# A change to a kernel

A Trainium2 kernel in Tile for eight cores. Each change is traced through the code before it is run; then its result is given, and at the end why.

## The inputs

From the reference program:

~~~python
D_MODEL = 1024
BATCH = 1
SEQ = 1024
DEPTH = 1
CONV_W = D_MODEL
CONV_K = 3
M_HEADS = 8
M_V = D_MODEL
M_DV = M_V // M_HEADS
M_DK = M_DV // 2
M_QK = M_HEADS * M_DK
QK_CONV_K = 4
CHUNK = 64
P_HEADS = 8
N_KEYS = 128
N_EXPERTS = N_KEYS * N_KEYS
P_TOPK = 16
P_DQ = 256
P_DKH = P_DQ // 2
P_BLOCK = 128
EPS = 1e-6
_IN_SIZES = (CONV_W, CONV_W, CONV_W, M_QK, M_QK, M_V, M_V, M_HEADS, M_HEADS, D_MODEL, D_MODEL)
IN_WIDTH = sum(_IN_SIZES)
SPLIT_IDX = tuple(int(s) for s in np.cumsum(_IN_SIZES)[:-1])
kernel_name = "hybrid_conv_mlstm_peer_block"
_drawn_inputs = setup_float32
def setup_float32(seed: int = 0) -> dict:
    key = jax.random.key(0)
    ks = jax.random.split(key, 24)
    L, D = DEPTH, D_MODEL
    def nrm(k, shape, scale):
        return jax.random.normal(k, shape, jnp.float32) * scale
    return {
        "x": nrm(ks[0], (BATCH, SEQ, D), 1.0),
        "c": nrm(ks[1], (BATCH, D), 1.0),
        "w_ada": nrm(ks[2], (L, D, 6 * D), 0.2 * D ** -0.5),
        "b_ada": nrm(ks[3], (L, 6 * D), 0.02),
        "norm1_pre": 1.0 + nrm(ks[4], (L, D), 0.05),
        "norm1_post": 1.0 + nrm(ks[5], (L, D), 0.05),
        "w_in": nrm(ks[6], (L, D, IN_WIDTH), D ** -0.5),
        "conv_a_w": nrm(ks[7], (L, CONV_K, CONV_W), CONV_K ** -0.5),
        "conv_qk_w": nrm(ks[8], (L, QK_CONV_K, 2 * M_QK), QK_CONV_K ** -0.5),
        "b_igate": nrm(ks[9], (L, M_HEADS), 0.1),
        "b_fgate": jnp.linspace(3.0, 6.0, M_HEADS, dtype=jnp.float32)[None, :] + nrm(ks[10], (L, M_HEADS), 0.1),
        "mh_norm_w": 1.0 + nrm(ks[11], (L, M_V), 0.05),
        "w_branch_a": nrm(ks[12], (L, CONV_W, D), CONV_W ** -0.5),
        "w_branch_m": nrm(ks[13], (L, M_V, D), M_V ** -0.5),
        "w_out": nrm(ks[14], (L, D, D), D ** -0.5),
        "norm2_pre": 1.0 + nrm(ks[15], (L, D), 0.05),
        "norm2_post": 1.0 + nrm(ks[16], (L, D), 0.05),
        "peer_wq": nrm(ks[17], (L, D, P_HEADS * P_DQ), D ** -0.5),
        "peer_subkeys": nrm(ks[18], (L, P_HEADS, 2, N_KEYS, P_DKH), P_DKH ** -0.5),
        "peer_u": nrm(ks[19], (L, N_EXPERTS, D), D ** -0.5),
        "peer_v": nrm(ks[20], (L, N_EXPERTS, D), D ** -0.5),
    }
def setup_float32(seed=0):
    import zlib
    import numpy as np
    out = dict(_drawn_inputs(seed))
    spreads = {}
    factors = {'norm1_pre': 3.208,
     'norm1_post': 4.194,
     'b_igate': 200.0,
     'mh_norm_w': 7.074,
     'norm2_post': 8.0}
    for name, (base, spread) in spreads.items():
        noise = np.random.default_rng([zlib.crc32(name.encode()), seed]).standard_normal(out[name].shape)
        drawn = base * np.exp(spread * noise) if base else spread * noise
        out[name] = __import__('jax').numpy.asarray(drawn.astype(out[name].dtype))
    for name, factor in factors.items():
        out[name] = (out[name] * factor).astype(out[name].dtype)
    return out
def setup_inputs():
    return {k: jnp.asarray(v).astype(jnp.bfloat16) for k, v in setup_float32(0).items()}
~~~

## The kernel

This version passes the check below. Parts that the changes do not touch are left out, as marked.

~~~python
import math
import concourse.bass as bass
import concourse.tile as tile
from concourse import mybir
from concourse.kernels.custom_comms.mesh import tile_mesh_allgather_device, tile_mesh_alltoall_device
AL = mybir.AluOpType
AF = mybir.ActivationFunctionType
F32 = mybir.dt.float32
F32R = mybir.dt.float32r
F16 = mybir.dt.float16
BF = mybir.dt.bfloat16
I32 = mybir.dt.int32
AX = mybir.AxisListType
RG = [list(range(8))]
KB = 1024
EPS = 1e-6
LN32 = math.log(32.0)
CORES = ("core_a", "core_b", "hbm")
def input_shard_spec():
    return {
        "peer_u": (None, CORES, None),
        "peer_v": (None, CORES, None),
        "w_ada": (None, CORES, None),
    }
def dbg(name, ap):
    pass
def kernel(tc, ins, outs):
    nc = tc.nc
    pid = nc.partition_id()
    V, S, G, PE = nc.vector, nc.scalar, nc.gpsimd, nc.tensor
    with tc.sbuf_pool(name="big", bufs=1) as big, tc.psum_pool(name="ps", bufs=4) as ps:
        uid = [0]
        def T(shape, dtype, off, name):
            return big.tile(shape, dtype, name=name, offset=int(off))
        def PB(tag, dtype=F32, width=None):
            uid[0] += 1
            return ps.tile([128, width or (2048 // mybir.dt.size(dtype))], dtype, name=f"ps{uid[0]}", tag=tag)
        HIT = [(T([128, 8, n, 128], F16, 2 * k0 * KB, f"HI{k0}"), k0) for k0, n in ((0, 2), (2, 2), (4, 4))]
        LOT = [(T([128, 8, 4, 128], F16, (16 + 2 * k0) * KB, f"LO{k0}"), k0) for k0 in (0, 4)]
        def kt_of(tiles, k):
            t_, k0 = [p for p in tiles if p[1] <= k][-1]
            return t_[:, :, k - k0, :]
        WADA = T([128, 16, 128], BF, 64 * KB, "WADA")
        WADB = T([128, 32, 128], BF, 56 * KB, "WADB")
        WA = T([128, 8, 1024], BF, 80 * KB, "WA")
        WM = T([128, 8, 1024], BF, 96 * KB, "WM")
        WO = T([128, 8, 1024], BF, 112 * KB, "WO")
        WIN = T([128, 8, 1040], BF, 128 * KB, "WIN")
        SMALL = 176.5 * KB
        cur = [SMALL]
        def A(shape, dtype, name):
            n = 1
            for s in shape[1:]:
                n *= s
            b = (n * mybir.dt.size(dtype) + 31) // 32 * 32
            t = T(shape, dtype, cur[0], name)
            cur[0] += b
            assert cur[0] <= 207.5 * KB, (name, cur[0] / KB)
            return t
        p1 = [144.5 * KB]
        def P1(shape, dtype, name):
            n = 1
            for s in shape[1:]:
                n *= s
            b = (n * mybir.dt.size(dtype) + 31) // 32 * 32
            t = T(shape, dtype, p1[0], name)
            p1[0] += b
            assert p1[0] <= SMALL, (name, p1[0] / KB)
            return t
        rows = A([128, 128], BF, "rows")
        G.memset(rows[:], 0.0)
        vec = lambda n, w: ins[n][0].rearrange("(a b) -> a b", b=w)
        rows2 = A([128, 128], BF, "rows2")
        G.memset(rows2[:], 0.0)
        rows3 = A([128, 128], BF, "rows3")
        G.memset(rows3[:], 0.0)
        XO = T([128, 1024], BF, 76 * KB, "XO")
        cb = A([128, 1], BF, "cb")
        WIF = A([128, 8, 16], BF, "WIF")
        gb = A([128, 2], BF, "gb")
        wada_r = ins["w_ada"][0].rearrange("p (j n) -> p j n", n=128)
        def ld(**kw):
            return tc.keep_in_program_order(nc.sync.dma_start(**kw))
        def queue_behind(ins_, other):
            tc.add_manual_dep(ins_.ins, other.ins.name,
                              mybir.DependencyInfo(mybir.DependencyClass.NoSync, mybir.DependencyReason.DATA),
                              reason="issue order")
        def lnexp():
            return tc.keep_in_program_order(S.preload_act_table_set("natural_log_exp_and_others"))
        ld(out=cb[:], in_=ins["c"][:, bass.ds(pid * 128, 128)].rearrange("o p -> p o"))
        ld(out=XO[:], in_=ins["x"][0][bass.ds(pid * 128, 128), :])
        ld(out=WADA[:], in_=wada_r[:, 0:16, :])
        ld(out=rows[56:64, :], in_=vec("norm1_pre", 128))
        ld(out=rows[8:56, :], in_=vec("b_ada", 128))
        wr = ins["w_in"][0].rearrange("(k p) n -> p k n", p=128)
        def win(dst, src, w):
            ld(out=WIN[:, :, dst : dst + w], in_=wr[:, :, bass.ds(src, w)])
        def after(dst, src):
            return V.tensor_copy(dst, src)
        win(0, pid * 64 + 3072, 64)
        win(64, pid * 64 + 3584, 64)
        wsq = lambda n: ins[n][0].rearrange("(k p) n -> p k n", p=128)
        identf = A([128, 128], F32, "identf")
        G.memset(identf[:], 1.0)
        G.affine_select(out=identf[:], in_=identf[:], pattern=[[-1, 128]], base=0, channel_multiplier=1,
                        compare_op=AL.is_equal, fill=0.0)
# ... lines 107 to 109 left out
        triu_c = G.affine_select(out=triuf[:], in_=onesf[:], pattern=[[1, 128]], base=0, channel_multiplier=-1,
                        compare_op=AL.is_ge, fill=0.0)
        queue_behind(G.dma_start(out=rows2[91:95, 0:64], in_=ins["conv_qk_w"][0][:, bass.ds(pid * 64, 64)]), triu_c)
        queue_behind(G.dma_start(out=rows2[91:95, 64:128], in_=ins["conv_qk_w"][0][:, bass.ds(pid * 64 + 512, 64)]), triu_c)
        queue_behind(G.dma_start(out=rows2[88:91, :], in_=ins["conv_a_w"][0][:, bass.ds(pid * 128, 128)]), triu_c)
        queue_behind(G.dma_start(out=gb[:, 0:1], in_=ins["b_igate"][:, bass.ds(pid, 1)].to_broadcast([128, 1])), triu_c)
        queue_behind(G.dma_start(out=gb[:, 1:2], in_=ins["b_fgate"][:, bass.ds(pid, 1)].to_broadcast([128, 1])), triu_c)
        identb = A([128, 128], BF, "identb")
        cst_b = V.tensor_copy(identb[:], identf[:])
        identh = A([128, 128], F16, "identh")
        cst_h = V.tensor_copy(identh[:], identf[:])
        triuh = A([128, 128], F16, "triuh")
        V.tensor_copy(triuh[:], triuf[:])
        onesh = A([128, 128], F16, "onesh")
        V.memset(onesh[:], 1.0)
        onesr = A([128, 128], F32R, "onesr")
# ... lines 126 to 138 left out
        cpc = V.tensor_copy(cc_[:], cb[:])
        queue_behind(cpc, cst_b)
        queue_behind(cpc, cst_h)
        se = A([128, 1], F32, "se")
        se_exp = S.activation(out=se[:], in_=cc_[:], func=AF.Exp, scale=-1.0)
        V.tensor_scalar(out=se[:], in0=se[:], scalar1=1.0, scalar2=None, op0=AL.add)
        V.reciprocal(se[:], se[:])
        V.tensor_mul(out=se[:], in0=se[:], in1=cc_[:])
        sil = A([128, 2], F16, "sil")
        V.tensor_copy(sil[:, 0:1], se[:])
        V.tensor_tensor(out=sil[:, 1:2], in0=se[:], in1=sil[:, 0:1], op=AL.subtract)
        def ada_part(W, n, name):
            pa = PB("a")
            for j in range(n):
                PE.matmul(pa[:, 2 * j : 2 * j + 2], lhsT=W[:, j, :], rhs=sil[:], start=True, stop=True)
            mine = A([128, n], F32, name + "m")
            red = V.tensor_reduce(out=mine[:], in_=pa[:, 0 : 2 * n].rearrange("p (j two) -> p j two", two=2), axis=AX.X, op=AL.add)
            every = A([128, 8, n], F32, name + "e")
            tile_mesh_allgather_device(tc, every[:], mine[:], "R p f -> S p R f", replica_groups=RG)
            out = A([128, n], F32, name)
            return (mine, red), out, lambda: V.tensor_reduce(out=out[:], in_=every[:].rearrange("p r n -> p n r"), axis=AX.X, op=AL.add)
        (ada1m, ada1_red), ada1, ada1_sum = ada_part(WADA, 16, "ada1")
        after(WIN[0:1, 0, 128:129], ada1m[0:1, 0:1])
        win(128, pid * 128 + 4096, 128)
        ld(out=WIF[:], in_=wr[:, :, 6144:6160])
# ... lines 164 to 166 left out
        rsx = A([128, 1], F32, "rsx")
        queue_behind(S.activation(out=sqj[:], in_=XO[:], func=AF.Square, accum_out=ssx[:]), se_exp)
        S.activation(out=rsx[:], in_=ssx[:], func=AF.Ln, scale=1.0 / 1024, bias=eps_c)
        S.activation(out=rsx[:], in_=rsx[:], func=AF.Exp, scale=-0.5)
        dg = A([128, 128], F32, "dg")
        dgi = V.tensor_scalar(out=dg[:], in0=identf[:], scalar1=rsx[:, 0:1], scalar2=None, op0=AL.mult)
        queue_behind(ada1_red, dgi)
        pr = PB("a")
        PE.matmul(pr[:, 0:128], lhsT=onesf[:], rhs=dg[:], start=True, stop=True)
        rst = A([128, 128], F32, "rst")
        S.copy(rst[:], pr[:, 0:128])
        pxo = PB("b", BF)
        for k in range(8):
            PE.transpose(pxo[:, k * 128 : (k + 1) * 128], XO[:, k * 128 : (k + 1) * 128], identb[:])
        xn = T([128, 8, 128], F32, 80 * KB, "xn")
        V.tensor_tensor(out=xn[:], in0=pxo[:].rearrange("p (a b) -> p a b", a=8), in1=rst[:].unsqueeze(1).to_broadcast([128, 8, 128]), op=AL.mult)
        xoT = A([128, 8, 128], BF, "xoT")
        pt = PB("a", BF)
        tr_rows = PE.transpose(pt[:, 0:128], rows[:], identb[:])
        fw = T([128, 512], F32R, 12*KB, "fw")
        V.tensor_copy(fw[:], XO[:, 0:512])
        wb = T([128, 128], F32R, 14*KB, "wb")
        V.tensor_copy(wb[:], identb[:])
        pw = PB("b")
        for _ in range(13):
            queue_behind(PE.matmul(pw[:], lhsT=wb[:], rhs=fw[:, 0:512], start=True, stop=True), tr_rows); PE.matmul(pw[:, 0:130], lhsT=wb[:], rhs=fw[:, 0:130], start=True, stop=True); PE.matmul(pw[:, 0:256], lhsT=wb[:], rhs=fw[:, 0:256], start=True, stop=True)
        cols = A([128, 96], F32, "cols")
        V.tensor_copy(cols[:], pt[:, 0:96])
        mods = A([128, 4, 8], F32, "mods")
        A1, G1, A2, G2 = (mods[:, j, :] for j in range(4))
        bias2 = A([128, 2, 8], F32, "bias2")
        B1, B2 = bias2[:, 0, :], bias2[:, 1, :]
        tmpa = A([128, 8], F32, "tmpa")
        V.tensor_tensor(out=B1, in0=ada1[:, 0:8], in1=cols[:, 8:16], op=AL.add)
        V.tensor_tensor(out=tmpa[:], in0=ada1[:, 8:16], in1=cols[:, 16:24], op=AL.add)
        V.scalar_tensor_tensor(out=A1, in0=tmpa[:], scalar=1.0, in1=cols[:, 56:64], op0=AL.add, op1=AL.mult)
        h32 = T([128, 8, 128], F32R, 84 * KB, "h32")
        HL = [T([128, n, 128], F16, (88 + k0 / 4) * KB, f"HL{k0}") for k0, n in ((0, 2), (2, 2), (4, 4))]
        hl = lambda k: HL[min(k // 2, 2)][:, k if k < 2 else k - 2 if k < 4 else k - 4, :]
        HL2 = [T([128, 4, 128], F16, (90 + j) * KB, f"HL2{j}") for j in range(2)]
        def affine(eng, out, k):
            if eng is S:
                S.activation(out=out, in_=xn[:, k, :], func=AF.Identity, scale=A1[:, k : k + 1], bias=B1[:, k : k + 1])
            else:
                return eng.tensor_scalar(out=out, in0=xn[:, k, :], scalar1=A1[:, k : k + 1], scalar2=B1[:, k : k + 1],
                                         op0=AL.mult, op1=AL.add)
        last_h32 = None
        for k in range(8):
            r_ = affine(S if k in (1, 3, 6) else V, hl(k), k)
        gate = after(WIN[0:1, 0, 656:657], HL[2][0:1, 0, 0:1])
        win(656, pid * 128, 128)
        for k in range(8):
            r_ = affine(S if k in (2, 5, 7) else V, h32[:, k, :], k)
            if k not in (2, 5, 7):
                queue_behind(r_, gate)
                last_h32 = r_
        tc.keep_in_program_order(S.copy(xoT[:], pxo[:].rearrange("p (a b) -> p a b", a=8)))
        pidv = V.partition_id()
        for j in range(2):
            wif = V.tensor_copy(WIN[:, :, 256 + j : 257 + j], WIF[:, :, bass.ds(pidv + 8 * j, 1)])
            queue_behind(wif, last_h32)
        for src, k0 in zip(HL, (0, 2, 4)):
            n = 4 if k0 == 4 else 2
            V.tensor_tensor(out=HL2[k0 // 4][:, k0 % 4 : k0 % 4 + n, :], in0=h32[:, k0 : k0 + n, :], in1=src[:], op=AL.subtract)
        flat = lambda t: t[:].rearrange("p r k t -> p r (k t)")
        gath = [(flat(dst), src[:].rearrange("p k t -> p (k t)")) for src, (dst, _) in zip(HL + HL2, HIT + LOT)]
        with tc.collective(replica_groups=RG, shared_outs=[o for o, _ in gath], sems=5) as cc:
            incs = [cc.remote_dma_broadcast_einops(o, i_, remote_sem=cc.sems[n], repeat="R p f -> S p R f")
                    for n, (o, i_) in enumerate(gath)]
            for n, (o, _) in enumerate(gath):
                cc.wait_inc(cc.sems[n], incs[n], acquire=[o])
        def half(dst, name, n, src=None):
            for j in range(n):
                w = 8 // n
                if src is not None:
                    after(dst[0:1, j * w, 0:1], src)
                ld(out=dst[:, j * w : (j + 1) * w, :], in_=wsq(name)[:, j * w : (j + 1) * w, :])
        after(WIN[0:1, 0, 272:273], HL2[1][0:1, 0, 0:1])
        for dst, src in ((272, pid * 128 + 5120), (784, pid * 128 + 2048), (912, pid * 128 + 1024)):
            win(dst, src, 128)
        def proj(col, w, two, tag, hook=None):
            res = [PB(tag), PB(tag)]
            passes = [(src, k) for src in ((HIT, LOT) if two else (HIT,)) for k in range(8)]
            for n, (src, k) in enumerate(passes):
                for hh in range(2):
                    PE.matmul(res[hh][0:w, :], lhsT=WIN[:, k, col : col + w], rhs=kt_of(src, k)[:, 4 * hh : 4 * hh + 4, :],
                              start=(n == 0), stop=(n == len(passes) - 1))
                if hook is not None and n == 1:
                    hook()
            return res
        off_uq = p1[0]
        uq = P1([128, 1040], F16, "uq")
        V.memset(uq[:, 0:3], 0.0)
        vt = P1([128, 8, 128], F16, "vt")
        ifs = A([128, 8, 2], F32, "ifs")
        pqk = [PB("a") for _ in range(2)]
        pv = [PB("b") for _ in range(4)]
        for ks in ((0, 1), (2, 3), (4, 5, 6, 7)):
            for k in ks:
                for hh in range(2):
                    tc.keep_in_program_order(PE.matmul(pqk[hh][:], lhsT=WIN[:, k, 0:128], rhs=kt_of(HIT, k)[:, 4 * hh : 4 * hh + 4, :],
                                                       start=(k == 0), stop=(k == 7)))
            for g in range(4):
                for j in range(2):
                    for k in ks:
                        tc.keep_in_program_order(PE.matmul(pv[g][:, j * 130 : j * 130 + 130], lhsT=kt_of(HIT, k)[:, g * 2 + j, :],
                                                           rhs=WIN[:, k, 128:258], start=(k == 0 and j == 0),
                                                           stop=(k == 7 and j == 1)))
            if ks[0] == 2:
                pt2 = PB("a", BF)
                PE.transpose(pt2[:, 0:128], rows2[:], identb[:])
                cols2 = A([128, 96], F32, "cols2")
                cols2_c = V.tensor_copy(cols2[:], pt2[:, 0:96])
        for hh in range(2):
            S.copy(uq[:, 3 + hh * 512 : 3 + (hh + 1) * 512], pqk[hh][:])
        for g in range(4):
            pvv = pv[g][:, 0:260].rearrange("p (j c) -> p j c", j=2)
            S.copy(vt[:, 2 * g : 2 * g + 2, :], pvv[:, :, 0:128])
            V.tensor_copy(ifs[:, 2 * g : 2 * g + 2, :], pvv[:, :, 128:130])
        gbf = A([128, 2], F32, "gbf")
        queue_behind(V.tensor_copy(gbf[:], gb[:]), cols2_c)
        gt = A([128, 8, 8], F32, "gt")
        ip, fp, t0, t1, lf, lx, acl = (gt[:, j, :] for j in range(7))
        V.tensor_copy(ip, ifs[:, :, 0])
        V.tensor_copy(fp, ifs[:, :, 1])
        V.tensor_scalar(out=ip, in0=ip, scalar1=gbf[:, 0:1], scalar2=None, op0=AL.add)
        V.tensor_scalar(out=fp, in0=fp, scalar1=gbf[:, 1:2], scalar2=None, op0=AL.add)
        S.activation(out=t0, in_=fp, func=AF.Abs)
        S.activation(out=t0, in_=t0, func=AF.Exp, scale=-1.0)
        gate_ln = S.activation(out=t0, in_=t0, func=AF.Ln, bias=one_c)
        V.tensor_scalar(out=t1, in0=fp, scalar1=0.0, scalar2=None, op0=AL.min)
        V.tensor_tensor(out=lf, in0=t1, in1=t0, op=AL.subtract)
        V.tensor_tensor_scan(out=lx, data0=lf, data1=lf, initial=0.0, op0=AL.add, op1=AL.bypass)
        dbg("lf", lf)
        V.tensor_tensor(out=lx, in0=lx, in1=lf, op=AL.subtract)
        pB = PB("a")
        PE.matmul(pB[:, 0:8], lhsT=triuf[:], rhs=lf, start=True, stop=False)
        PE.matmul(pB[:, 0:8], lhsT=onesf[:], rhs=lx, start=False, stop=True)
        AB = A([128, 16], F32, "AB")
        ac = AB[:, 0:8]
        V.tensor_copy(AB[:, 8:16], pB[:, 0:8])
        V.tensor_tensor(out=ac, in0=ip, in1=pB[:, 0:8], op=AL.subtract)
        acl_i = V.tensor_scalar(out=acl, in0=ac, scalar1=-LN32, scalar2=None, op0=AL.add)
        dbg("ac", ac)
        MR = P1([128, 1024], F32, "MR")
        mR = P1([128, 1024], F32, "mR")
        pAB = PB("a")
        PE.matmul(pAB[0:16, 0:128], lhsT=AB[:], rhs=identf[:], start=True, stop=True)
        ABr = A([16, 128], F32, "ABr")
        V.tensor_copy(ABr[:], pAB[0:16, 0:128])
        ABd = tc.dram_tile([16, 128], F32, name="ABd")
        ld(out=ABd, in_=ABr[:])
        ld(out=WADB[:], in_=wada_r[:, 16:48, :])
        for j, dst in enumerate((MR, mR)):
            ld(out=dst[:], in_=ABd[8 * j : 8 * j + 8, :].rearrange("(o a) b -> o (a b)", o=1).to_broadcast([128, 1024]))
        ld(out=rows3[0:8, :], in_=vec("norm1_post", 128))
        ld(out=rows3[8:16, :], in_=vec("norm2_pre", 128))
        ld(out=rows3[16:24, :], in_=vec("norm2_post", 128))
        ld(out=rows3[24:25, :], in_=ins["mh_norm_w"][:, bass.ds(pid * 128, 128)])
        for dst, src in ((400, pid * 128 + 7184), (528, pid * 128 + 6160)):
            win(dst, src, 128)
        V.tensor_tensor_scan(out=MR[:], data0=MR[:], data1=zc[:].to_broadcast([128, 1024]), initial=0.0, op0=AL.max, op1=AL.max)
        V.tensor_tensor(out=mR[:], in0=mR[:], in1=MR[:], op=AL.add)
        dbg("MR", MR[:])
        qkc = P1([128, 1024], F16, "qk_")
        kt = P1([64, 1024], F16, "k_")
        qk = [qkc[0:64, :], kt[:]]
        cq = T([128, 1024], F32, 41 * KB, "cq")
        th = P1([128, 1024], F16, "th")
        queue_behind(S.activation(out=cq[:], in_=uq[:, 0:1024], func=AF.Copy, scale=cols2[:, 91:92]), gate_ln)
        for j in range(1, 4):
            queue_behind(V.scalar_tensor_tensor(out=cq[:], in0=uq[:, j : j + 1024], scalar=cols2[:, 91 + j : 92 + j], in1=cq[:],
                                                op0=AL.mult, op1=AL.add), acl_i)
        S.activation(out=th[:], in_=cq[:], func=AF.Tanh, scale=0.5)
        V.scalar_tensor_tensor(out=qkc[:], in0=th[:], scalar=1.0, in1=cq[:], op0=AL.add, op1=AL.mult)
        ld(out=kt[:], in_=qkc[64:128, :])
        half(WA, "w_branch_a", 2)
        UN = [T([128, 4, 1024], BF, (64 + 8 * (j % 2)) * KB, f"UN{j}") for j in range(4)]
        ur = ins["peer_u"][0].rearrange("(b p) d -> p b d", p=128)
        for j in range(2):
            ld(out=UN[j][:], in_=ur[:, 4 * j : 4 * j + 4, :])
        half(WM, "w_branch_m", 2)
        half(WO, "w_out", 2)
        pass
        pass
        Wt = P1([128, 36 * 128], F16, "Wt")
        md = P1([128, 128], F32, "md")
        WO_ = [i * 8 * 128 - 128 * (i * (i - 1) // 2) for i in range(8)]
        for i in range(8):
            b, o = i * 128, WO_[i]
            V.tensor_scalar(out=md[:], in0=MR[:, b : b + 128], scalar1=ac[:, i : i + 1], scalar2=None, op0=AL.max)
            S.activation(out=Wt[:, o : o + 128], in_=md[:], func=AF.Exp, scale=-1.0, bias=acl[:, i : i + 1])
            if i < 7:
                S.activation(out=Wt[:, o + 128 : o + 1024 - b], in_=MR[:, b + 128 :], func=AF.Exp, scale=-1.0, bias=acl[:, i : i + 1])
            V.tensor_tensor(out=Wt[:, o : o + 128], in0=Wt[:, o : o + 128], in1=triuh[:], op=AL.mult)
        for hh in range(2):
            sl = slice(hh * 512, (hh + 1) * 512)
            S.activation(out=mR[:, sl], in_=mR[:, sl], func=AF.Exp, scale=-2.0, bias=leps_c)
        tho = P1([128, 1024], F16, "tho")
        pt3_ = PB("a", BF)
        PE.transpose(pt3_[:, 0:128], rows3[:], identb[:])
        cols3 = A([128, 25], F32, "cols3")
        V.tensor_copy(cols3[:], pt3_[:, 0:25])
        _, ada2, ada2_sum = ada_part(WADB, 32, "ada2")
        c32 = T([128, 1024], F32, 32 * KB, "c32")
        up = T([128, 1032], F32, 36 * KB, "up")
        cv = T([128, 1024], F32, 41 * KB, "cv")
        w64 = A([128, 3], F32, "w64")
        off_ya = cur[0]
        YA = A([128, 8, 128], F16, "YA")
        V.tensor_scalar(out=w64[:], in0=cols2[:, 88:91], scalar1=1.0 / 64, scalar2=None, op0=AL.mult)
        G.memset(up[:, 0:2], 0.0)
        for hh, pp in enumerate(proj(656, 128, True, "b")):
            S.copy(c32[:, hh * 512 : (hh + 1) * 512], pp[:])
        for hh, pp in enumerate(proj(272, 128, False, "a")):
            S.activation(out=tho[:, hh * 512 : (hh + 1) * 512], in_=pp[:], func=AF.Tanh, scale=0.5)
        for hh, pp in enumerate(proj(784, 128, True, "b")):
            V.tensor_tensor(out=up[:, 2 + hh * 512 : 2 + (hh + 1) * 512], in0=pp[:], in1=c32[:, hh * 512 : (hh + 1) * 512],
                            op=AL.mult)
        S.activation(out=cv[:], in_=up[:, 0:1024], func=AF.Copy, scale=w64[:, 0:1])
        V.scalar_tensor_tensor(out=cv[:], in0=up[:, 1:1025], scalar=w64[:, 1:2], in1=cv[:], op0=AL.mult, op1=AL.add)
        V.scalar_tensor_tensor(out=cv[:], in0=up[:, 2:1026], scalar=w64[:, 2:3], in1=cv[:], op0=AL.mult, op1=AL.add)
        pbb = proj(912, 128, True, "b")
        num, den = [], []
        Pt = [T([128, 512], F16, off_uq + j * KB, f"Pt{j}") for j in range(2)] + [P1([128, 512], F16, f"Pt{j}") for j in range(2, 4)]
        n_ = 0
        for hh in range(2):
            num.append(PB("b"))
            den.append(PB("b"))
            for i in range(4 * hh + 4):
                P = Pt[n_ % 4]
                n_ += 1
                b = i * 128
                lo = max(b, hh * 512)
                w = (hh + 1) * 512 - lo
                o = lo - hh * 512
                wo = WO_[i] + lo - b
                psc = PB("a")
                PE.matmul(psc[:, 0:w], lhsT=qk[1][:, b : b + 128], rhs=qk[0][:, lo : lo + w], start=True, stop=True)
                V.tensor_tensor(out=P[:, 0:w], in0=psc[:, 0:w], in1=Wt[:, wo : wo + w], op=AL.mult)
                st, sp = i == 0, i == 4 * hh + 3
                PE.matmul(num[hh][:, o:512], lhsT=vt[:, i, :], rhs=P[:, 0:w], start=st, stop=sp)
                PE.matmul(den[hh][:, o:512], lhsT=onesh[:], rhs=P[:, 0:w], start=st, stop=sp)
            if hh == 0:
                for h2_, pp in enumerate(pbb):
                    V.tensor_tensor(out=YA[:, 4 * h2_ : 4 * h2_ + 4, :], in0=pp[:].rearrange("p (s t) -> p s t", s=4),
                                    in1=cv[:, h2_ * 512 : (h2_ + 1) * 512].rearrange("p (s t) -> p s t", s=4), op=AL.mult)
                YAR = A([128, 8, 128], F16, "YAR")
# ... lines 415 to 418 left out
        YM = A([128, 8, 128], F16, "YM")
        last_ym = None
        def norm(hh):
            nonlocal last_ym
            sl = slice(hh * 512, (hh + 1) * 512)
            sq = T([128, 512], F32R, 20 * KB, f"sq{hh}")
            e1 = T([128, 512], F32, 22 * KB, f"e1{hh}")
            fl = T([128, 512], F32, (24 + 2 * hh) * KB, f"fl{hh}")
            S.activation(out=sq[:], in_=num[hh][:], func=AF.Square, scale=128.0 ** -0.5)
            S.activation(out=e1[:], in_=den[hh][:], func=AF.Square, scale=EPS ** 0.5)
            pq = PB("a")
            tc.keep_in_program_order(PE.matmul(pq[:], lhsT=onesr[:], rhs=sq[:], start=True, stop=True))
            V.scalar_tensor_tensor(out=fl[:], in0=mR[:, sl], scalar=1e19, in1=e1[:], op0=AL.min, op1=AL.max)
            V.scalar_tensor_tensor(out=fl[:], in0=pq[:], scalar=1e-18, in1=fl[:], op0=AL.add, op1=AL.add)
            queue_behind(S.activation(out=fl[:], in_=fl[:], func=AF.Ln), lse)
            S.activation(out=fl[:], in_=fl[:], func=AF.Exp, scale=-0.5)
            V.tensor_tensor(out=nt[hh][:], in0=num[hh][:], in1=fl[:], op=AL.mult)
            V.scalar_tensor_tensor(out=nt[hh][:], in0=tho[:, sl], scalar=1.0, in1=nt[hh][:], op0=AL.add, op1=AL.mult)
            last_ym = V.tensor_scalar(out=YM[:, 4 * hh : 4 * hh + 4, :], in0=nt[hh][:].rearrange("p (s t) -> p s t", s=4),
                            scalar1=cols3[:, 24:25], scalar2=0.5, op0=AL.mult, op1=AL.mult)
        norm(0)
        res_ga = proj(528, 128, False, "a", lambda: norm(1))
        YMR = A([128, 8, 128], F16, "YMR")
        tile_mesh_alltoall_device(tc, YMR[:], YM[:], replica_groups=RG)
        adb = A([128, 4, 8], F32, "adb")
        queue_behind(ada2_sum(), last_ym)
        V.tensor_tensor(out=adb[:].rearrange("p j r -> p (j r)"), in0=ada2[:], in1=cols[:, 24:56], op=AL.add)
        V.tensor_tensor(out=G1, in0=adb[:, 0, :], in1=cols3[:, 0:8], op=AL.mult)
        V.tensor_copy(B2, adb[:, 1, :])
        V.scalar_tensor_tensor(out=A2, in0=adb[:, 2, :], scalar=1.0, in1=cols3[:, 8:16], op0=AL.add, op1=AL.mult)
        V.tensor_tensor(out=G2, in0=adb[:, 3, :], in1=cols3[:, 16:24], op=AL.mult)
        YG = T([128, 8, 2, 128], F16, 28 * KB, "YG")
        YGR = A([128, 8, 2, 128], F16, "YGR")
        for kind, col in ((0, 528), (1, 400)):
            for hh, pp in enumerate(proj(col, 128, False, "a") if kind else res_ga):
                S.activation(out=YG[:, 4 * hh : 4 * hh + 4, kind, :], in_=pp[:].rearrange("p (s t) -> p s t", s=4),
                             func=AF.Tanh, scale=0.5)
        tile_mesh_alltoall_device(tc, YGR[:].rearrange("p s c t -> p s (c t)"), YG[:].rearrange("p s c t -> p s (c t)"),
                                  replica_groups=RG)
        U = T([128, 8, 2048], BF, 32 * KB, "U")
        def u_part(j, behind=None):
            for blk in range(4 * j, 4 * j + 4):
                pu = PB("b" if j == 3 else "a", BF)
                for k in range(8):
                    t_ = PE.transpose(pu[:, k * 128 : (k + 1) * 128], UN[j][:, blk % 4, k * 128 : (k + 1) * 128], identb[:])
                    if behind is not None and k == 0:
                        queue_behind(t_, behind)
                on_act = blk in (8, 9, 10, 12) if behind is not None else blk % 2
                eng = S.copy if on_act else V.tensor_copy
                cp = eng(U[:, :, blk * 128 : (blk + 1) * 128], pu[:].rearrange("p (k e) -> p k e", k=8))
                if behind is not None:
                    queue_behind(cp, last_rs if on_act else last_h2)
        SKN = T([128, 16, 128], BF, 160 * KB, "SKN")
        ld(out=SKN[:], in_=ins["peer_subkeys"][0].rearrange("h c n d -> n (h c) d"))
# ... lines 473 to 475 left out
        WQ = T([128, 8, 2048], BF, 0, "WQ")
        half(WQ, "peer_wq", 4, YGR[0:1, 0, 0, 0:1])
        q4 = 128 * KB
        MH = T([128, 8, 128], F16, q4, "MH")
        mt = [T([128, 512], F32, q4 + 4 * KB + 2 * KB * j, f"mt{j}") for j in range(4)]
        pAs, pMs = [PB("b") for _ in range(2)], [PB("b") for _ in range(2)]
        for pps, Wt_, src in ((pAs, WA, YAR), (pMs, WM, YMR)):
            for cc in range(8):
                for k in range(8):
                    PE.matmul(pps[cc // 4][:, (cc % 4) * 128 : (cc % 4 + 1) * 128], lhsT=Wt_[:, k, cc * 128 : (cc + 1) * 128],
                              rhs=src[:, k, :], start=(k == 0), stop=(k == 7))
        r4 = lambda t: t[:].rearrange("p (s t) -> p s t", s=4)
        for hh in range(2):
            sl = slice(4 * hh, 4 * hh + 4)
            V.scalar_tensor_tensor(out=r4(mt[hh]), in0=YGR[:, sl, 0, :], scalar=1.0, in1=r4(pAs[hh]), op0=AL.add, op1=AL.mult)
        for hh in range(2):
            sl = slice(4 * hh, 4 * hh + 4)
            tc.keep_in_program_order(V.scalar_tensor_tensor(out=r4(mt[2 + hh]), in0=YGR[:, sl, 1, :], scalar=1.0, in1=r4(pMs[hh]), op0=AL.add, op1=AL.mult))
            tc.keep_in_program_order(V.scalar_tensor_tensor(out=MH[:, sl, :], in0=r4(mt[hh]), scalar=64.0, in1=r4(mt[2 + hh]), op0=AL.mult, op1=AL.add))
        py = [PB("a") for _ in range(2)]
        for kh in range(2):
            for d in range(8):
                o = py[d // 4][:, (d % 4) * 128 : (d % 4 + 1) * 128]
                for k in range(4 * kh, 4 * kh + 4):
                    last_wo = PE.matmul(o, lhsT=WO[:, k, d * 128 : (d + 1) * 128], rhs=MH[:, k, :],
                                        start=(k == 0 and d % 4 == 0), stop=(k == 7 and d % 4 == 3))
        sqy = T([128, 8, 128], BF, q4 + 12 * KB, "sqy")
        sqz = T([128, 8, 128], BF, q4 + 16 * KB, "sqz")
        yw = T([128, 8, 128], F32, q4 + 20 * KB, "yw")
        h2 = T([128, 8, 128], F32, q4 + 24 * KB, "h2")
        H2 = T([128, 8, 128], F16, q4 + 28 * KB, "H2")
        x1T = A([128, 8, 128], F32, "x1T")
        HS = [slice(4 * hh, 4 * hh + 4) for hh in range(2)]
        v4_ = lambda t: t[:].rearrange("p (s t) -> p s t", s=4)
        gb4 = lambda g, sl: g[:, sl].unsqueeze(2).to_broadcast([128, 4, 128])
        rb4 = lambda: rst[:].unsqueeze(1).to_broadcast([128, 4, 128])
        lnexp()
        def rms(sq, scale, bias):
            pss = PB("b")
            for k in range(8):
                PE.matmul(pss[:, 0:128], lhsT=onesb[:], rhs=sq[:, k, :], start=(k == 0), stop=(k == 7))
            tc.keep_in_program_order(S.activation(out=rst[:], in_=pss[:, 0:128], func=AF.Ln, scale=scale, bias=eps_c))
            return tc.keep_in_program_order(S.activation(out=rst[:], in_=rst[:], func=AF.Exp, scale=-0.5, bias=bias))
        for hh in range(2):
            S.activation(out=sqy[:, HS[hh], :], in_=v4_(py[hh]), func=AF.Square)
        for hh in range(2):
            V.tensor_tensor(out=yw[:, HS[hh], :], in0=v4_(py[hh]), in1=gb4(G1, HS[hh]), op=AL.mult)
        first_rs = rms(sqy, 0.25 / 1024, lhalf_c)
        for sl in HS:
            tc.keep_in_program_order(V.tensor_tensor(out=yw[:, sl, :], in0=yw[:, sl, :], in1=rb4(), op=AL.mult))
            last_x1 = tc.keep_in_program_order(V.tensor_tensor(out=x1T[:, sl, :], in0=yw[:, sl, :], in1=xoT[:, sl, :], op=AL.add))
            S.activation(out=sqz[:, sl, :], in_=x1T[:, sl, :], func=AF.Square)
        for sl in HS:
            queue_behind(V.tensor_tensor(out=yw[:, sl, :], in0=x1T[:, sl, :], in1=gb4(A2, sl), op=AL.mult), last_x1)
        last_rs = rms(sqz, 1.0 / 1024, zc[:])
        for sl in HS:
# ... lines 532 to 534 left out
        for g in range(2):
            pk = PB("a", BF)
            for j in range(8):
                t_ = PE.transpose(pk[:, j * 128 : (j + 1) * 128], SKN[:, g * 8 + j, :], identb[:])
                if j == 0:
                    queue_behind(t_, last_wo)
            queue_behind(S.copy(skT[:, g * 8 : g * 8 + 8, :], pk[:].rearrange("p (a b) -> p a b", a=8)), (first_rs, last_rs)[g])
        for j in range(2, 4):
            u_part(j, last_wo)
        HA = T([128, 8, 8, 128], F16, 64 * KB, "HA")
        tile_mesh_allgather_device(tc, HA[:].rearrange("p r k t -> p r (k t)"), H2[:].rearrange("p k t -> p (k t)"),
                                   "R p f -> S p R f", replica_groups=RG)
        VV = T([128, 16, 1024], BF, 80 * KB, "VV")
        vr = ins["peer_v"][0].rearrange("(b p) d -> p b d", p=128)
        for j in range(4):
            after(VV[0:1, 4 * j, 0:1], HA[0:1, 0, 0, 0:1])
            ld(out=VV[:, 4 * j : 4 * j + 4, :], in_=vr[:, 4 * j : 4 * j + 4, :])
        qh = T([128, 2, 16, 128], F16, 120 * KB, "qh")
        sc = T([128, 16, 128], I32, 112 * KB, "sc")
        iot = A([128, 128], I32, "iot")
        G.iota(iot[:], pattern=[[1, 128]], base=0, channel_multiplier=0)
        def queries(g):
            pq = PB("a")
            for j in range(4):
                m = g * 4 + j
                for k in range(8):
                    PE.matmul(pq[:, j * 128 : (j + 1) * 128], lhsT=WQ[:, k, m * 128 : (m + 1) * 128], rhs=H2[:, k, :],
                              start=(k == 0), stop=(k == 7))
            r4 = pq[:].rearrange("p (s t) -> p s t", s=4)
            S.copy(qh[:, 0, 4 * g : 4 * g + 4, :], r4)
            V.tensor_tensor(out=qh[:, 1, 4 * g : 4 * g + 4, :], in0=r4, in1=qh[:, 0, 4 * g : 4 * g + 4, :], op=AL.subtract)
        def scores(g):
            pS = PB("a")
            for j in range(4):
                m = g * 4 + j
                for s_ in range(2):
                    PE.matmul(pS[:, j * 128 : (j + 1) * 128], lhsT=qh[:, s_, m, :], rhs=skT[:, m, :], start=(s_ == 0),
                              stop=(s_ == 1))
            V.scalar_tensor_tensor(out=sc[:, 4 * g : 4 * g + 4, :], in0=pS[:].bitcast(I32).rearrange("p (a b) -> p a b", a=4),
                                   scalar=-128, in1=iot[:].unsqueeze(1).to_broadcast([128, 4, 128]), op0=AL.bitwise_and,
                                   op1=AL.bitwise_or)
# ... lines 576 to 581 left out
        tk = [12 * KB]
        def K(shape, dtype, name):
            n = 1
            for s in shape[1:]:
                n *= s
            t = T(shape, dtype, tk[0], name)
            tk[0] += (n * mybir.dt.size(dtype) + 31) // 32 * 32
            assert tk[0] <= 32 * KB, name
            return t
        NEG = -3.0e38
# ... lines 592 to 610 left out
        V.scalar_tensor_tensor(out=ci, in0=ci, scalar=-256, in1=code[:].unsqueeze(1).to_broadcast([128, 8, 50]),
                               op0=AL.bitwise_and, op1=AL.bitwise_or)
# ... lines 613 to 619 left out
        V.tensor_tensor(out=ge[:], in0=s16[:], in1=s16[:, :, 0:1].to_broadcast([128, 8, 16]), op=AL.subtract)
        S.activation(out=ge[:], in_=ge[:], func=AF.Exp)
        gs = K([128, 8], F32, "gs")
        V.tensor_reduce(out=gs[:], in_=ge[:], axis=AX.X, op=AL.add)
        V.reciprocal(gs[:], gs[:])
        EG = K([128, 3, 128], BF, "EG")
        V.tensor_tensor(out=EG[:, 2, :].rearrange("p (h k) -> p h k", h=8), in0=ge[:],
                        in1=gs[:].unsqueeze(2).to_broadcast([128, 8, 16]), op=AL.mult)
        rk = K([128, 2, 8, 16], I32, "rk")
        si = s16[:].bitcast(I32)
        V.tensor_scalar(out=rk[:, 0, :, :], in0=si, scalar1=0xF0, scalar2=4, op0=AL.bitwise_and, op1=AL.arith_shift_right)
        V.tensor_scalar(out=rk[:, 1, :, :], in0=si, scalar1=0xF, scalar2=None, op0=AL.bitwise_and)
# ... lines 632 to 634 left out
        V.tensor_scalar(out=ki[:], in0=v16[:].bitcast(I32), scalar1=127, scalar2=None, op0=AL.bitwise_and)
# ... lines 636 to 651 left out
        EGT = A([128, 3, 128], BF, "EGT")
        V.tensor_copy(EGT[:], pt3[:, 0:384].rearrange("p (a b) -> p a b", a=3))
        GZ = T([128, 16, 4, 8, 32], BF, 128 * KB, "GZ")
        GS = [T([128, 8, 16, 32], BF, (16 + 8 * j) * KB, f"GS{j}") for j in range(2)]
        GR = [T([128, 8, 16, 32], BF, 8 * (j % 2) * KB, f"GR{j}") for j in range(4)]
        OA = T([128, 128, 64], BF, 112 * KB, "OA")
        OB = T([128, 128, 64], BF, 160 * KB, "OB")
        def zphase(half):
            for blk in range(16):
                pz = PB("b")
                for k in range(8):
                    rhs = HA[:, :, k, half * 64 : half * 64 + 64].rearrange("p r (c t) -> p c r t", c=2)
                    PE.matmul(pz[:], lhsT=U[:, k, blk * 128 : (blk + 1) * 128], rhs=rhs, start=(k == 0), stop=(k == 7))
                S.activation(out=GZ[:, blk, 2 * half : 2 * half + 2, :, :].rearrange("p c r t -> p (c r t)"), in_=pz[:],
                             func=AF.Gelu_apprx_tanh)
        tab = T([128, 16, 64], BF, off_ym, "tab")
        EJ = T([128, 2, 8, 64], BF, off_ya, "EJ")
# ... lines 669 to 671 left out
        def gates(half):
            E = EGT[:, :, half * 64 : half * 64 + 64]
# ... lines 674 to 685 left out
            for c2 in range(2):
# ... lines 687 to 695 left out
                tile_mesh_alltoall_device(tc, GR[ch][:].rearrange("p s n t -> p s (n t)"),
                                          gs_[:].rearrange("p s n t -> p s (n t)"), replica_groups=RG, stream="g")
        def gmul(half):
            for c2 in range(2):
                ch = half * 2 + c2
                g_ = GZ[:, :, ch, :, :]
                V.tensor_tensor(out=g_, in0=g_, in1=GR[ch][:].rearrange("p r n t -> p n r t"), op=AL.mult)
        fin = {}
        def vphase(t0, t1, j):
            nt_ = t1 - t0
            YS = T([128, 8, 8, nt_], BF, (32 + 8 * (j % 2)) * KB, f"YS{j}")
            YR = T([128, 8, 8, nt_], BF, (48 + 8 * (j % 2)) * KB, f"YR{j}")
# ... lines 708 to 720 left out
        def finish(t0, t1, j):
# ... lines 722 to 726 left out
            YR = fin[j]
# ... lines 728 to 760 left out
            OT = T([np_, 8, dj * 128], BF, (64 + 8 * (j % 2)) * KB, f"OT{j}")
# ... lines 762 to 774 left out
~~~

## The check

Each version is built for the chip and then run in the instruction-level simulator with its race detector on. The run must end, and the outputs must be finite and agree with the reference within bounds. A version can fail by a data race, a semaphore race, a deadlock, NaN or inf, wrong values, a read of memory that it has not written, or a refusal by the build. The simulator fills memory that was never written with NaN and refuses most reads of bytes that still belong to an earlier tile. Tile gives a tile its slot at its first write; tiles of one tag take their slots in the order in which the code first writes them, while other ready work may be reordered; a deadlock over slots is found when the kernel is built. The race detector takes semaphore waits and drains, with what follows from them, as order. Queue order serves between TensorE's matmuls and transposes, except in the row-tile case below; on another engine it does not order a compute instruction's write after an earlier compute instruction's read, whatever the distance. It also counts as data races, when nothing orders them, two engines on one PSUM bank and 32-partition quadrant, reads included; two matmuls from different row tiles of one tiling mode into one bank and quadrant; and two Pool instructions in which different Q7 cores both read or both write the same 16 partitions, the cores being counted from each operand's start partition. A wait on an engine's compute instruction covers its earlier compute instructions. Most reads of SBUF or PSUM bytes last written under another tensor's name are refused, padding included.

## Change 1, to the kernel above

~~~diff
--- before.py
+++ after.py
@@ -189,7 +189,7 @@
         V.tensor_copy(wb[:], identb[:])
         pw = PB("b")
         for _ in range(13):
-            queue_behind(PE.matmul(pw[:], lhsT=wb[:], rhs=fw[:, 0:512], start=True, stop=True), tr_rows); PE.matmul(pw[:, 0:130], lhsT=wb[:], rhs=fw[:, 0:130], start=True, stop=True); PE.matmul(pw[:, 0:256], lhsT=wb[:], rhs=fw[:, 0:256], start=True, stop=True)
+            queue_behind(PE.matmul(pw[:], lhsT=identb[:], rhs=fw[:, 0:512], start=True, stop=True), tr_rows); PE.matmul(pw[:, 0:130], lhsT=identb[:], rhs=fw[:, 0:130], start=True, stop=True); PE.matmul(pw[:, 0:256], lhsT=identb[:], rhs=fw[:, 0:256], start=True, stop=True)
         cols = A([128, 96], F32, "cols")
         V.tensor_copy(cols[:], pt[:, 0:96])
         mods = A([128, 4, 8], F32, "mods")
~~~

### Trace

1. The diff has one hunk, in the loop `for _ in range(13):`. Three matmuls per trip into `pw` change `lhsT=wb[:]` to `lhsT=identb[:]`; `rhs` stays `fw[:, 0:512]`, `fw[:, 0:130]`, `fw[:, 0:256]`. Touched: the stationary operand (tile `wb`, F32R, 128x128, at 14 KB, against `identb`, BF, 128x128, from `A`), and PSUM tile `pw = PB("b")`. No semaphore, tag, shape or index changes.

2. Who writes `identb` before these reads? `cst_b = V.tensor_copy(identb[:], identf[:])` fills all 128x128 elements under that name. It is read earlier by `PE.transpose(pxo[:, ...], XO[:, ...], identb[:])` and by `tr_rows = PE.transpose(pt[:, 0:128], rows[:], identb[:])`. Tile tracks the read-after-write from VectorE to TensorE. The bytes lie above `SMALL = 176.5 * KB`, and nothing printed is allocated over them. Initialisation closes with the `cst_b` line.

3. Does `wb` still stand in order without readers? `V.tensor_copy(wb[:], identb[:])` remains. `wb` spans 14 KB to 14.5 KB (128 x 4 bytes = 512), and `fw` spans 12 KB to 14 KB. Later, `HIT` with k0=4 covers 8 KB to 16 KB; its first tile-level write is the broadcast receive. `wb` formerly was released after its TensorE readers; now it is released after its VectorE writer. The release depends on all accessors, so the receive waits on that copy. `fw` still has its matmul readers, so its own release is unchanged. An unread tile is no fault in the check.

4. Are the operand dtypes legal together? Before, both were F32R: `wb = T([128, 128], F32R, ...)` and `fw = T([128, 512], F32R, ...)`. After, the stationary operand is `identb = A([128, 128], BF, "identb")` and the moving operand stays F32R. Is there another matmul in the code mixing a 4-byte operand with a 2-byte one?

5. Sampling the printed matmuls: `lhsT=onesf[:], rhs=dg[:]` pairs `onesf` (its allocation is left out) with F32; `lhsT=triuf[:], rhs=lf` likewise uses an F32 `lf`; `lhsT=AB[:], rhs=identf[:]` is F32 with F32; `lhsT=onesr[:], rhs=sq[:]` is F32R with F32R, and `onesr` exists beside `onesh` and `onesf` to match `sq`. 

6. The 2-byte matmuls do mix: `lhsT=W[:, j, :]` is BF while `rhs=sil[:]` is F16; `lhsT=WIN[:, k, 0:128]` is BF with F16 `HIT`; `lhsT=Wt_[:, k, ...]` is BF with F16 `YAR`. So unequal dtypes as such are accepted, but every mix is between 2-byte types. No printed line pairs a 4-byte operand with a 2-byte one.

7. What does the machine do with fp32-class operands? The language states that a separate weight load is "not fp32/fp32r — matmul loads those itself". The F32R path therefore carries its own weight load inside the matmul, while a bf16 stationary operand takes the separate LDWEIGHTS. A matmul with a bf16 stationary operand and an F32R moving operand falls between the two forms. The Trainium skill does not say outright that the mixture is refused. The code itself points to the restriction: `wb` is a copy of `identb` with the same values, made only to have an F32R identity beside F32R `fw`, and `onesr` serves the same end. A build assertion that both operands be 4-byte floats or neither is the natural consequence.

8. If the build accepted the mixture, would results change? `pw` is never read in the printed lines; the matmuls write a scratch bank with `start=True`. The tag "b" has 4 slots; `pw` is written after `pxo` and before the four `pv` tiles, as before. Each write reaches at most 512 fp32 columns, 2048 bytes, one bank. Identity times finite `XO` values is finite. No value fault arises.

9. Ordering on TensorE: `queue_behind(..., tr_rows)` still covers the first matmul of each trip; the other two had no such edge before either. All write the same bank from one full row tile (128 contraction rows), and TensorE queue order serves there. No cross-engine access to the bank of `pw` is added. Races close on that.

10. Weighing: memory, slots, ordering and values stay sound. The one altered property is the operand pair, BF stationary with F32R moving, at the first trip's first matmul, `PE.matmul(pw[:], lhsT=identb[:], rhs=fw[:, 0:512], ...)`. It is met while the kernel is traced, before any simulation, and on every schedule. The forecast is a refusal by the build over mixed 32-bit and 16-bit matmul operands; the remaining doubt is that no stated rule names the pair.

Verdict before the run: the build refuses it (chance of passing: 12 in 100).

### Result

The version was refused by the build.

~~~text
AssertionError: matmul: lhsT has dtype dt.bfloat16 and rhs dt.float32r; when either input is float32 or float32r both must have the same dtype (the compiler back end fails NEFF generation with NCC_IBIR034 "Mixing of 32-bit and non-32-bit Matmult inputs not supported"); tensor_copy one operand into a tile of the other's dtype
~~~

## Trying a fix

Step 10 found this fault: the message's lhsT of dt.bfloat16 is `identb`, and its rhs of dt.float32r is `fw`. The repair must give both one dtype; declaring `fw` as BF does so for all three widths and keeps `identb` as the stationary operand.

~~~diff
--- before.py
+++ after.py
@@ -184,5 +184,5 @@
         pt = PB("a", BF)
         tr_rows = PE.transpose(pt[:, 0:128], rows[:], identb[:])
-        fw = T([128, 512], F32R, 12*KB, "fw")
+        fw = T([128, 512], BF, 12*KB, "fw")
         V.tensor_copy(fw[:], XO[:, 0:512])
         wb = T([128, 128], F32R, 14*KB, "wb")
~~~

The copy from the BF tile `XO` into `fw` is exact, and each of the three matmuls now reads two BF operands and writes F32 columns of one bank. `fw` shrinks to 12 to 13 KB, inside its old bytes, so no neighbour is touched. The unread `wb` remains, and the receive into `HIT` must wait for its writing copy. The remaining risk is a second fault in that release, or a hidden limit, and it weighs little. Chance of passing: 94 in 100.

The patched version passed the check.

The run confirms that one dtype for both operands passes the check; the patched version was not run on a chip. The try said that the repair must give both operands one dtype, which is too strict: beside the BF `identb`, the assertion would also accept an F16 `fw`, as it accepts the BF with F16 pairs elsewhere in the kernel. The patch cures the mixed pair for the check and adds no order. It gives up the `F32R` moving operand, while `identb` stays the stationary one as the change intended. `wb` and its copy are left without a reader and could go. No other printed matmul shows the slip.

## Why change 1 failed

When either matmul input is float32 or float32r, both must have the same dtype; the build's assertion states this and stops the build while the code is traced, before any schedule exists. The kernel before the change met the rule through `wb`, a copy of `identb` with the same values in `F32R`. The change left that copy standing but read the original.

On a chip. The build refuses this version, so no program exists and nothing reaches a chip.

The trace in hindsight. The forecast was right. Step 4 set out the pair, and step 7 decided it by reading `wb` as "made only to have an F32R identity beside F32R `fw`"; steps 5 and 6 supported this with the printed pairings. Step 7 remained an inference, and the message settles the doubt left in step 10. Step 5 relied in part on `onesf`, whose allocation is left out, and said so. Steps 2, 3, 8 and 9, on initialisation, slots, values and ordering, were not exercised by the refused build; the patched version, with its narrower `fw`, passed with the unread `wb` of step 3 in place. Step 7's wording of the rule, "both operands be 4-byte floats or neither", is too loose: the message asks for the same dtype, so float32 beside float32r is refused as well. That does not touch the forecast.

To carry over. When a change swaps one matmul operand for a tile with the same values, compare the declared dtypes of `lhsT` and `rhs`: if either is float32 or float32r, both must be that same dtype.
